# A change to a kernel

A Trainium2 kernel in raw Bass. Each change is traced through the code before it is run; then its result is given, and at the end why.

## The inputs

From the reference program:

~~~python
D_MODEL = 1024
BATCH = 1
SEQ = 256
DEPTH = 1
DEC_BATCH = 8
DEC_SEQ = 4
PAST_LEN = 1024
PAGE_SIZE = 128
ATT_HEAD_DIM = 64
ATT_WIDTH = D_MODEL // 2
ATT_HEADS = ATT_WIDTH // ATT_HEAD_DIM
DILATIONS = ((128, 1), (512, 4), (2048, 16))
MAX_WINDOW = 2048
ATT_BLOCK = 128
ROPE_DIM = ATT_HEAD_DIM // 4
ROPE_THETA = 500000.0
SSM_HEAD_DIM = 64
SSM_WIDTH = D_MODEL - ATT_WIDTH
SSM_HEADS = SSM_WIDTH // SSM_HEAD_DIM
SSM_GROUPS = 2
SSM_STATE = 128
CONV_WIDTH = 4
CONV_CH = SSM_WIDTH + 2 * SSM_GROUPS * SSM_STATE
SSM_CHUNK = 128
MIX_WIDTH = ATT_WIDTH + SSM_WIDTH
IN_WIDTH = 3 * ATT_WIDTH + SSM_WIDTH + SSM_HEADS + CONV_CH
N_MEM = 256
MEM_HEADS = 4
MEM_HEAD_DIM = 128
MEM_WIDTH = MEM_HEADS * MEM_HEAD_DIM
N_EXPERTS = 32
TOP_K = 4
D_FF = D_MODEL
SWIGLU_LIMIT = 7.0
SWIGLU_ALPHA = 1.702
MOE_BLOCK = 128
NORM_EPS = 1e-6
kernel_name = 'hymba_dilated_ssd_moe_decode_step'
~~~

The reference program's inputs, by name, type and shape:

~~~text
x_prompt: float32 [1, 256, 1024]
x_sample: float32 [8, 4, 1024]
cache_win_k: float32 [1, 8, 1024, 8, 64]
cache_win_v: float32 [1, 8, 1024, 8, 64]
state_conv: float32 [1, 8, 3, 1024]
state_ssm: float32 [1, 8, 8, 64, 128]
cache_mem_k: float32 [1, 8, 256, 4, 128]
cache_mem_v: float32 [1, 8, 256, 4, 128]
mem_prompt: float32 [1, 256, 1024]
norm_mix: float32 [1, 1024]
w_in: float32 [1, 1024, 3080]
q_gain: float32 [1, 64]
k_gain: float32 [1, 64]
conv_w: float32 [1, 4, 1024]
conv_b: float32 [1, 1024]
dt_bias: float32 [1, 8]
a_log: float32 [1, 8]
d_skip: float32 [1, 8]
ssm_out_gain: float32 [1, 512]
w_out: float32 [1, 1024, 1024]
norm_mem: float32 [1, 1024]
mem_in_gain: float32 [1, 1024]
w_mem_q: float32 [1, 1024, 512]
w_mem_k: float32 [1, 1024, 512]
w_mem_v: float32 [1, 1024, 512]
mem_q_gain: float32 [1, 128]
mem_k_gain: float32 [1, 128]
w_mem_o: float32 [1, 512, 1024]
norm_ffn: float32 [1, 1024]
w_router: float32 [1, 1024, 32]
b_router: float32 [1, 32]
w_gate_up: float32 [1, 32, 1024, 2048]
b_gate_up: float32 [1, 32, 2048]
w_down: float32 [1, 32, 1024, 1024]
b_down: float32 [1, 32, 1024]
~~~

## The kernel

This version passes the check below. Parts that the changes do not touch are left out, as marked.

~~~python
from contextlib import ExitStack
import concourse.bass as bass
import concourse.mybir as mybir
import numpy as np
F32 = mybir.dt.float32
I32 = mybir.dt.int32
U32 = mybir.dt.uint32
ALU = mybir.AluOpType
ACT = mybir.ActivationFunctionType
AX = mybir.AxisListType
P = 128
D = 1024
KT = D // P
SEQ = 256
NB = 8
NS = 4
NTS = NB * NS
PAST = 1024
NTOK = SEQ + NTS
ROWS = [P, P, NTS]
COL0 = [0, P, 2 * P]
AH, DH = 8, 64
SH, NST = 8, 128
MH, MD, NM = 4, 128, 256
NE, FF = 32, 1024
TOPK = 4
EPS = 1e-6
SLOTS = 64
# ... lines 29 to 74 left out
    step = row % NS
# ... lines 76 to 79 left out
        nk = np.arange(NTS)
# ... lines 81 to 106 left out
def build(nc, a, o, until=99):
# ... lines 108 to 111 left out
    with ExitStack() as ctx:
# ... lines 113 to 115 left out
        def sem(name):
            if name not in sems:
                sems[name] = ctx.enter_context(nc.semaphore(name))
            return sems[name]
        ring = sb("ring", [P, RING, UNIT])
        X = sb("X", [P, 3, D])
# ... lines 122 to 129 left out
        npass_i = sb("npass_i", [P, 1], I32)
        AR = 18800
        arena = sb("arena", [P, AR])
        PS = ctx.enter_context(nc.psum_tensor("PS", [P, 8, 512], F32))
        def cst(n):
            r, c, w = const_at[n]
            return CN[0:r, c:c + w]
        def rowp(n, rows=P):
            c, w = row_at[n]
            return RP[0:rows, c:c + w]
# ... lines 140 to 142 left out
        def ar(at, *dims):
            n = int(np.prod(dims))
            assert at + n <= AR, (at, dims)
            v = arena[:, at:at + n]
            if len(dims) == 1:
                return v
            names = "abcde"[:len(dims)]
            return v.rearrange("p (" + " ".join(names) + ") -> p " + " ".join(names),
                               **{names[i]: dims[i] for i in range(len(dims))})
# ... lines 152 to 167 left out
        ident = cst("ident")
        XN = ar(0, 3, D)
        hT = ar(3072, KT, NTOK)
# ... lines 171 to 180 left out
        UT = ar(16496, 8, NTOK)
        SC = ar(17000, D)
        QB = ar(0, 4, NB, NTS)
# ... lines 184 to 186 left out
        SCO = [ar(5376, 8, P), ar(3200, 8, SEQ)]
        PT = ar(13528, 2, 8, P)
        XB = ar(11008, 3, 768)
        XD = ar(1152, 3, 512)
        XDE = ar(2688, 3, 512)
        HT0 = ar(4224, 512)
        CM = ar(4736, 2, NB, NTS)
        SEG = ar(5376, SH, P)
# ... lines 195 to 200 left out
        BNM = ar(16496, 2, NB, P)
# ... lines 202 to 204 left out
        HMT = ar(5376, KT, NM)
# ... lines 206 to 208 left out
        MQ = ar(10496, 3, MH, MD)
        QMT = ar(12032, MH, NTOK)
        QMB = ar(13184, MH, NB, 32)
        SMM = ar(14208, MH, NM)
# ... lines 213 to 215 left out
        MP = ar(16256, 2, D)
# ... lines 217 to 219 left out
        BD = ar(7424, D)
# ... lines 221 to 225 left out
        SELW = ar(10464, 3, 2, SLOTS)
# ... lines 227 to 230 left out
        EROW = ar(12896, SLOTS)
        POSM = ar(12960, NE + 1, 3)
        GW = ar(13060, NE + 1, 3)
# ... lines 234 to 240 stand in the diff
        DTR = sm(56, 3, SH)
        DTA = sm(80, 3, SH)
        DTV = sm(104, 3, SH)
        ACU = sm(128, 3, SH)
# ... lines 245 to 251 left out
        NMX = sm(296, 3, 8)
        DEN = sm(320, 3, 8)
# ... lines 254 to 257 left out
        CNT = sm(428, 4)
# ... lines 259 to 263 left out
        def _(pe):
            mm = nc.tensor.matmul
            def transpose_rows(src, tiles, n0, free=None):
                for t in tiles:
                    pe.wait_ge(sem("rows_normed"), n0 + t + 1)
                    n = ROWS[t]
                    for k in range(KT):
                        bank, col = (2 * t + k // 4, k % 4 * P) if t < 2 else (4, k * n)
# ... lines 272 to 274 left out
            def loaded(name):
                u = U[name]
                pe.wait_ge(sem(f"slot{u % RING}_loaded"), 16 * slot_loads(u + 1, u % RING))
# ... lines 278 to 390 left out
            for p in range(4):
                last = mm(PS[:, 0, 64 + 8 * p:72 + 8 * p],
                          DREP[0:NTS, 2 * p:2 * p + 2, :].rearrange("p h d -> p (h d)"), cst("bsel"),
                          start=True, stop=True)
            last.then_inc(sem("cumulated"), 1)
# ... lines 396 to 407 stand in the diff
                if t:
# ... lines 409 to 418 left out
                for half in range(2):
# ... lines 420 to 431 stand in the diff
                        last = mm(PS[:, 7, g * 256:(g + 1) * 256], UT[:, 6 + g, P:2 * P],
                                  HT0[:, g * 256:(g + 1) * 256], start=True, stop=True)
                    last.then_inc(sem("y_carried_ready"), 1)
                if t == 2:
                    pe.wait_ge(sem("h0t_kept"), NB)
                    pe.wait_ge(sem("cm_ready"), 1)
                    for g in range(2):
                        for b in range(NB):
# ... lines 440 to 454 stand in the diff
            pe.wait_ge(sem("bnm_ready"), 1)
# ... lines 456 to 493 left out
                        pe.wait_ge(sem("y_kept"), 3)
# ... lines 495 to 534 left out
            def project_rows(lhs, nk, w_of, sem_out):
                for t in range(2):
                    for half in range(2):
                        w = w_of(half)
                        for k in range(nk):
                            last = mm(PS[:, 2 * t + half, :], lhs[:, k, t * P:(t + 1) * P], w(k),
# ... lines 541 to 554 stand in the diff
            for t in range(2):
                pe.wait_ge(sem("rows_normed"), 3 + t + 1)
# ... lines 557 to 581 left out
            for t in range(2):
# ... lines 583 to 598 stand in the diff
                for h in range(MH):
                    last = nc.tensor.transpose(PS[:, 3 + t, h * n:(h + 1) * n], MQ[0:n, t, h, :], ident[0:n, 0:n])
# ... lines 601 to 623 left out
            for g in range(2):
# ... lines 625 to 659 left out
                for h in range(MH):
                    last = mm(PS[:, 4, h * NTS + 16 * g:h * NTS + 16 * g + 16], MOM[:, h * P:(h + 1) * P],
# ... lines 662 to 673 stand in the diff
            for t in range(3):
                for k in range(KT):
                    last = mm(PS[0:ROWS[t], 5, t * NE:(t + 1) * NE], hT[:, k, COL0[t]:COL0[t] + ROWS[t]], WR[:, k, :],
# ... lines 677 to 679 left out
            for t in range(3):
                n = ROWS[t]
                for s in range(t + 1):
                    m = ROWS[s]
                    lhs = (cst("strict") if s == t else cst("ones"))[0:m, 0:n]
                    mm(PS[0:n, 6, t * NE:(t + 1) * NE], lhs, MSK[0:m, s, :], start=s == 0, stop=s == t)
            for s in range(3):
# ... lines 687 to 706 stand in the diff
                for k in range(KT):
                    for t in range(3):
                        m = ROWS[t]
                        last = mm(PS[:, 2, k * SLOTS:(k + 1) * SLOTS], XN[0:m, t, k * P:(k + 1) * P],
                                  SEL[0:m, t, :], start=t == 0, stop=t == 2)
                last.then_inc(sem("gathered"), 1)
            def scatter(n, t):
                pe.wait_ge(sem("scatter_added"), n + 1)
                for half in range(2):
                    r = slice(64 * half, 64 * half + 64)
# ... lines 717 to 722 stand in the diff
                gather(r * (NE + 1))
                with pe.Fori(0, NE) as e:
                    it = r * NE + e
# ... lines 726 to 728 left out
                    pe.wait_ge(sem("act_ready"), it + 1)
# ... lines 730 to 734 left out
                    for k in range(KT):
                        j = k // 2
                        if k % 2 == 0:
                            pe.wait_ge(sem(f"slot{j}_loaded"), 16 * slot_loads(front, j) + 16 + it * 16)
# ... lines 739 to 746 left out
                    pe.wait_ge(sem("y_rows_ready"), it + 1)
# ... lines 748 to 753 stand in the diff
                    last.then_inc(sem("act_turned"), 1)
                    scatter(3 * q + 1, 1)
                    pe.wait_ge(sem("at_ready"), it + 1)
                    for k in range(KT):
                        j = 4 + k // 4
                        if k % 4 == 0:
                            pe.wait_ge(sem(f"slot{j}_loaded"), 16 * slot_loads(front, j) + 16 + it * 16)
                        if k == 4:
                            scatter(3 * q + 2, 2)
                        w = slot(j, 4, D)
# ... lines 764 to 770 stand in the diff
                    pe.wait_ge(sem("selw_ready"), it + 1)
                    for t in range(3):
                        n = ROWS[t]
                        last = nc.tensor.transpose(PS[:, 3, COL0[t]:COL0[t] + n],
                                                   SELW[0:n, t].rearrange("p a s -> p (a s)"), ident[0:n, 0:n])
                    last.then_inc(sem("sw_turned"), 1)
# ... lines 777 to 781 left out
        def _(dve):
            v = nc.vector
            own, roots = [0], [0]
            def step(ins):
                own[0] += 1
                ins.then_inc(sem("dve_steps"), 1)
            def settle():
                dve.wait_ge(sem("dve_steps"), own[0])
            def bc(ap, axis, n):
                ap = ap.unsqueeze(axis)
                shape = list(ap.shape)
                shape[axis] = n
                return ap.to_broadcast(shape)
            def inverse_root(dst):
                roots[0] += 1
# ... lines 797 to 812 stand in the diff
                    dve.wait_ge(sem("rows_turned"), n0 + t + 1)
                    for b in range(2):
                        src = (PS[:, 2 * t + b, :] if t < 2 else PS[:, 4, 4 * b * n:4 * (b + 1) * n])
                        src = src.rearrange("p (k n) -> p k n", k=4)
                        dst = hT[:, 4 * b:4 * b + 4, COL0[t]:COL0[t] + n]
                        if gain is None:
                            ins = v.tensor_copy(dst, src)
                        else:
                            ins = v.tensor_tensor(dst, src, bc(colp(gain)[:, 4 * b:4 * b + 4], 2, n), ALU.mult)
                        if b:
                            ins.then_inc(sem("cols_ready"), 1)
# ... lines 824 to 832 left out
            def rope(x, n, heads, cos, sin, scratch):
# ... lines 834 to 843 left out
                return v.tensor_tensor(x2, t[2], t[3], ALU.add)
            step(v.memset(SSQ, 1.0))
            dve.wait_ge(sem("dve_steps"), 1)
# ... lines 847 to 853 stand in the diff
                dve.wait_ge(sem("proj_kept"), 3 + t)
                x = QK[:, t].rearrange("p j h d -> p (j h) d")
                head_norm(x, P, 2 * AH, DH, None, QSC)
# ... lines 857 to 954 left out
            for t in range(3):
# ... lines 956 to 961 left out
                dve.wait_ge(sem("y_within_ready"), t)
                seg = SEG[0:n, :, 0:n].rearrange("p (a h) q -> p a h q", a=2)
                src = PS[0:n, 4:6, 0:4 * n].rearrange("p a (h q) -> p a h q", h=4)
# ... lines 965 to 971 left out
                v.tensor_tensor(seg, seg, bc(STM[0:n, :, 0:n], 2, 4), ALU.mult).then_inc(sem("decay_ready"), 1)
# ... lines 973 to 986 left out
                dve.wait_ge(sem("y_within_ready"), t + 1)
                v.tensor_tensor(y, y, PS[0:n, 6, :], ALU.add).then_inc(sem("y_kept"), 1)
                dve.wait_ge(sem("y_kept"), t + 1)
                dve.wait_ge(sem("z_silu_ready"), t + 1)
                v.tensor_tensor(y, y, Z[0:n, t, :], ALU.mult).then_inc(sem("y_gated"), 1)
                if t < 2:
                    dve.wait_ge(sem("chunk_state_ready"), t + 1)
                    if t == 1:
# ... lines 995 to 1003 stand in the diff
            for n in range(8):
# ... lines 1005 to 1007 left out
                v.tensor_tensor(dst, dst, PS[:, 4 + n % 2, :].rearrange("p (b n) -> p b n", b=4),
                                ALU.add).then_inc(sem("h_updated"), 1)
# ... lines 1010 to 1021 left out
            for g in range(2):
# ... lines 1023 to 1027 left out
                v.tensor_tensor(SS[:, 640:672], PS[:, 7, P:P + NTS], cst(f"bias_new{g}"),
                                ALU.add).then_inc(sem("scores_s_kept"), 1)
# ... lines 1030 to 1038 left out
                step(v.tensor_scalar(HD, cst("head8"), RDEN[:, 2, g:g + 1], None, ALU.mult))
                settle()
                dve.wait_ge(sem("att_rows_ready"), g + 1)
# ... lines 1042 to 1066 stand in the diff
                    ins = v.tensor_tensor(HMT[:, 4 * b:4 * b + 4, t * P:(t + 1) * P],
                                          PS[:, 5 + b, :].rearrange("p (k n) -> p k n", k=4),
                                          bc(colp("mem_in_gain")[:, 4 * b:4 * b + 4], 2, P), ALU.mult)
                ins.then_inc(sem("hm_kept"), 1)
            dve.wait_ge(sem("mkv_kept"), 2)
# ... lines 1072 to 1078 stand in the diff
                dve.wait_ge(sem("mq_kept"), t + 1)
                head_norm(MQ[0:n, t], n, MH, MD, None, SMM[:, :, 0:MD])
                v.tensor_tensor(MQ[0:n, t], MQ[0:n, t], bc(rowp("mem_q_gain", n), 1, MH),
# ... lines 1082 to 1087 left out
            for i in range(2):
# ... lines 1089 to 1091 left out
                b0 = (6, 0)[i]
# ... lines 1093 to 1097 left out
            for g in range(2):
# ... lines 1099 to 1107 left out
                if g:
                    dve.wait_ge(sem("mo_ready"), 3)
# ... lines 1110 to 1117 stand in the diff
            step(v.memset(GW, 0.0))
            dve.wait_ge(sem("logits_ready"), 1)
# ... lines 1120 to 1143 left out
            v.tensor_reduce(MSK, OH4.rearrange("p t j e -> p t e j"), AX.X, ALU.add).then_inc(sem("routed"), 1)
# ... lines 1145 to 1147 left out
            v.tensor_reduce(GW[:, 0:NE, :].rearrange("p e t -> p t e"), OH4.rearrange("p t j e -> p t e j"), AX.X,
                            ALU.add).then_inc(sem("gw_ready"), 1)
            dve.wait_ge(sem("ranks_ready"), 1)
            pos = POSM[:, 0:NE, :].rearrange("p e t -> p t e")
# ... lines 1152 to 1158 stand in the diff
            settle()
            step(v.tensor_reduce(NPF, TS[:, 0:NPASS_MAX - 1], AX.X, ALU.add))
            settle()
            v.tensor_scalar(npass_i[:, 0:1], NPF, 1.0, None, ALU.add).then_inc(sem("npass_ready"), 1)
# ... lines 1163 to 1182 stand in the diff
                v.tensor_scalar(EROW[0:NE, :], cst("ones")[0:NE, 0:SLOTS], erow_of[0:NE, bass.ds(e, 1)], None,
                                ALU.mult).then_inc(sem("erow_ready"), 1)
            erow_of = CN[:, const_at["ident"][1]:const_at["ident"][1] + P]
            dve.wait_ge(sem("npass_ready"), 1)
            npass = dve.value_load(npass_i[0:1, 0:1], min_val=1, max_val=NPASS_MAX)
# ... lines 1188 to 1206 stand in the diff
                    v.tensor_scalar(U1, gu[:, :, :, 1], 7.0, -7.0, ALU.min, ALU.max).then_inc(sem("up_ready"), 1)
                    dve.wait_ge(sem("sigmoid_ready"), it + 1)
                    v.tensor_tensor(SG, SG, G1, ALU.mult).then_inc(sem("gated"), 1)
                    dve.wait_ge(sem("gated"), it + 1)
# ... lines 1211 to 1220 stand in the diff
                for t in range(3):
                    n = ROWS[t]
# ... lines 1223 to 1229 stand in the diff
            v.memset(OH4[:, 0, 0, 0:1], 0.0).then_inc(sem("x_final"), 1)
        @block.scalar
        def _(act):
            s = nc.scalar
            heads_rooted = [0]
            def root(dst, sums, width):
                s.activation(dst, sums, ACT.Sqrt, scale=1.0 / width, bias=cst("eps")[0:dst.shape[0], :]
                             ).then_inc(sem("roots_ready"), 1)
            def root_heads(rows, heads, width):
# ... lines 1239 to 1251 stand in the diff
                             accum_out=SSQ[0:n, t:t + 1]).then_inc(sem("y_squared"), 1)
# ... lines 1253 to 1259 stand in the diff
            act.wait_ge(sem("params_loaded"), 32)
            act.wait_ge(sem("small_cleared"), 1)
            s.activation(AEX, rowp("a_log"), ACT.Exp)
            for i in range(8):
# ... lines 1264 to 1267 left out
                s.copy(dst, PS[:, i, :]).then_inc(sem("proj_kept"), 1)
# ... lines 1269 to 1274 left out
            for m in range(8):
                bank = (2 + m) % 8
# ... lines 1277 to 1310 left out
            for i in range(2):
                nk = (i + 1) * P
                act.wait_ge(sem("max_ready"), i + 1)
                for h in range(8):
                    ins = s.activation(SCO[i][:, h, :], SCO[i][:, h, :], ACT.Exp, bias=NMX[:, i, h:h + 1],
# ... lines 1316 to 1325 left out
            for i in range(2):
                act.wait_ge(sem("probs_turned"), i + 1)
                banks = (2, 3, 5, 6)
                for j in range(i + 1):
                    for c in range(2):
                        ins = s.copy(PT[:, j, 4 * c:4 * c + 4, :],
                                     PS[:, banks[2 * j + c], :].rearrange("p (h q) -> p h q", h=4))
                ins.then_inc(sem("probs_kept"), 1)
# ... lines 1334 to 1340 left out
            s.activation(DECS, PS[:, 0, 64:96].rearrange("p (c b) -> p c b", c=4),
# ... lines 1342 to 1352 stand in the diff
                    act.wait_ge(sem("y_gated"), t)
# ... lines 1354 to 1359 left out
            s.copy(HOUT, PS[:, 2, :].rearrange("p (c n) -> p c n", c=4)).then_inc(sem("state_rows_kept"), 1)
            act.wait_ge(sem("h_added"), 8)
            for g in range(2):
# ... lines 1363 to 1368 left out
                s.activation(SS, SS, ACT.Exp, bias=NMX[:, 2, g:g + 1], scale=DH ** -0.5,
                             accum_out=DEN[:, 2, g:g + 1]).then_inc(sem("exp_ready"), 1)
                act.wait_ge(sem("probs_turned"), 3 + g)
                s.copy(PTS[:, 0:4, :], PS[:, 3, :].rearrange("p (j r) -> p j r", j=4))
                s.copy(PTS[:, 4, :], PS[:, 4, 0:P]).then_inc(sem("probs_s_kept"), 1)
                s.copy(PTS[0:NTS, 5, :], PS[0:NTS, 4, P:2 * P]).then_inc(sem("probs_s_kept"), 1)
            act.wait_ge(sem("att_s_ready"), 2)
# ... lines 1376 to 1390 stand in the diff
                       PS[:, 6 + t, :].rearrange("p (h n) -> p h n", h=MH)).then_inc(sem("mk_turned_kept"), 1)
# ... lines 1392 to 1398 stand in the diff
                act.wait_ge(sem("mq_turned"), t + 1)
                s.copy(QMT[:, :, t * P:(t + 1) * P],
# ... lines 1401 to 1407 left out
            for i in range(2):
# ... lines 1409 to 1411 left out
                for h in range(MH):
                    ins = s.activation(SMM[:, h, :], PS[:, (6, 0)[i] + h // 2, h % 2 * 256:(h % 2 + 1) * 256], ACT.Exp,
# ... lines 1414 to 1422 left out
            for g in range(2):
# ... lines 1424 to 1429 left out
                s.activation(SS2, PS[:, 6, 0:NM], ACT.Exp, bias=NMX[:, 0, 4 + g:5 + g], scale=MD ** -0.5,
                             accum_out=DEN[:, 0, 4 + g:5 + g]).then_inc(sem("exp_ready"), 1)
                act.wait_ge(sem("probs_turned"), 7 + g)
                s.copy(PTM[:, 0, 0:2, :], PS[:, 7, 0:256].rearrange("p (j r) -> p j r", j=2)
# ... lines 1434 to 1448 stand in the diff
            with act.Fori(0, npass) as r:
                keep_gathered(r * (NE + 1))
                with act.Fori(0, NE) as e:
                    it = r * NE + e
                    q = r * (NE + 1) + e
                    act.wait_ge(sem("gate_ready"), it + 1)
                    s.activation(SG, G1, ACT.Sigmoid, scale=1.702).then_inc(sem("sigmoid_ready"), 1)
                    keep_gathered(q + 1)
                    act.wait_ge(sem("act_turned"), it + 1)
# ... lines 1458 to 1464 stand in the diff
            g_ = nc.gpsimd
            def bc(ap, axis, n):
                ap = ap.unsqueeze(axis)
                shape = list(ap.shape)
                shape[axis] = n
                return ap.to_broadcast(shape)
# ... lines 1471 to 1511 left out
                    pool.wait_ge(sem("h0_turned"), NB)
# ... lines 1513 to 1548 left out
        def _(sp):
# ... lines 1550 to 1594 left out
            for u, name in enumerate(UNITS):
# ... lines 1596 to 1599 left out
                if name.startswith("mem"):
                    i = int(name[3:])
                    M = slot(name, 2, 4, MH * MD)
                    for j, kv in enumerate("kv"):
                        src = a["cache_mem_" + kv][0, 2 * i:2 * i + 2].rearrange("b (t p) h d -> p (b t) (h d)", p=P)
# ... lines 1605 to 1615 left out
            def load_expert(j, e):
                src = gu[e, j] if j < 4 else dn[e, j - 4]
                dst = slot(j, 2, 2 * FF) if j < 4 else slot(j, 4, D)
                if not isinstance(e, int):
                    src = (gu[bass.ds(e, 1), j] if j < 4 else dn[bass.ds(e, 1), j - 4]).rearrange("a p t n -> (a p) t n")
                sp.dma_start(dst, src).then_inc(sem(f"slot{j}_loaded"), 16)
            base = len(UNITS) - RING
            for j in range(RING):
# ... lines 1624 to 1626 left out
                sp.wait_ge(sem(freed[name][0]), freed[name][1])
                load_expert(j, 0)
            def next_expert(used, e):
                for j in range(RING):
                    if j == 3:
                        sp.wait_ge(sem("gate_up_ready"), used + 1)
                    elif j == 5:
                        sp.wait_ge(sem("down_ready"), used + 1)
                    else:
                        sp.wait_ge(sem("expert_units_used"), 4 * used + (j + 1 if j < 3 else 4))
# ... lines 1637 to 1642 stand in the diff
                    with sp.Fori(0, NE) as e:
                        next_expert(r * NE + e - 1, e)
            sp.wait_ge(sem("x_final"), 1)
            sp.dma_start(o["y_prompt"][0].rearrange("(t p) d -> p t d", p=P), X[:, 0:2, :]).then_inc(sem("rows_stored"), 16)
            sp.dma_start(o["y_sample"].rearrange("b t d -> (b t) d"), X[0:NTS, 2, :]).then_inc(sem("rows_stored"), 16)
            sp.wait_ge(sem("rows_stored"), 32)
            sp.wait_ge(sem("prompt_state_stored"), 16)
            sp.wait_ge(sem("window_stored"), 64)
            sp.wait_ge(sem("conv_stored"), 32)
            sp.wait_ge(sem("states_stored"), 16)
            sp.wait_ge(sem("mem_stored"), 32)
# ... lines 1654 to 1687 left out
~~~

## The check

Each version is built for the chip and then run in the instruction-level simulator with its race detector on. The run must end, and the outputs must be finite and agree with the reference within bounds. A version can fail by a data race, a semaphore race, a deadlock, NaN or inf, wrong values, a read of memory that it has not written, or a refusal by the build. The simulator fills memory that was never written with NaN and refuses most reads of bytes that still belong to an earlier tile.

## Change 1, to the kernel above

~~~diff
--- before.py
+++ after.py
@@ -234,7 +234,6 @@
         MSK = ar(13160, 3, NE)
         LG = ar(13256, 3, NE)
         OH4 = ar(13352, 3, TOPK, NE)
-        GWT = ar(13736, NTOK)
         SSQ = sm(0, 3)
         RS = sm(3, 3)
         SSH = sm(8, 48)
@@ -396,12 +395,13 @@
             loaded("h0")
             pe.wait_ge(sem("probs_kept"), 2)
             H0 = slot("h0", NB, 4, NST)
-            for b in range(NB):
-                if b >= 2:
-                    pe.wait_ge(sem("h0t_kept"), b - 1)
-                for p in range(4):
-                    last = nc.tensor.transpose(PS[:, 1 + b % 2, p * P:(p + 1) * P], H0[:, b, p, :], ident)
-                last.then_inc(sem("h0_turned"), 1)
+            def turn_states(b0, b1):
+                for b in range(b0, b1):
+                    if b >= 2:
+                        pe.wait_ge(sem("h0t_kept"), b - 1)
+                    for p in range(4):
+                        last = nc.tensor.transpose(PS[:, 1 + b % 2, p * P:(p + 1) * P], H0[:, b, p, :], ident)
+                    last.then_inc(sem("h0_turned"), 1)
             H0T = slot("scratch", NB, 512)
             for t in range(3):
                 n = ROWS[t]
@@ -420,12 +420,10 @@
                     last = mm(PS[0:n, 4 + half, 0:4 * n], cst("ones")[0:n, 0:n],
                               DTRI[0:n, 4 * half:4 * half + 4, 0:n], start=True, stop=True)
                 last.then_inc(sem("arow_ready"), 1)
-                pe.wait_ge(sem("decay_ready"), t + 1)
-                pe.wait_ge(sem("y_kept"), t)
-                for h in range(SH):
-                    last = mm(PS[0:n, 6, h * DH:(h + 1) * DH], SEG[0:n, h, 0:n], XD[0:n, t, h * DH:(h + 1) * DH],
-                              start=True, stop=True)
-                last.then_inc(sem("y_within_ready"), 1)
+                if t < 2:
+                    turn_states(4 * t, 4 * t + 4)
+                if t:
+                    pe.wait_ge(sem("y_kept"), t)
                 if t == 1:
                     pe.wait_ge(sem("state_ready"), 1)
                     for g in range(2):
@@ -440,15 +438,20 @@
                             last = mm(PS[0:NTS, 7, g * 256:(g + 1) * 256], CM[:, g, b, :],
                                       H0T[:, b, g * 256:(g + 1) * 256], start=b == 0, stop=b == NB - 1)
                     last.then_inc(sem("y_carried_ready"), 1)
+                pe.wait_ge(sem("decay_ready"), t + 1)
+                for h in range(SH):
+                    last = mm(PS[0:n, 6, h * DH:(h + 1) * DH], SEG[0:n, h, 0:n], XD[0:n, t, h * DH:(h + 1) * DH],
+                              start=True, stop=True)
+                last.then_inc(sem("y_within_ready"), 1)
                 if t < 2:
                     pe.wait_ge(sem("xde_ready"), 1)
-                    pe.wait_ge(sem("h0t_kept"), NB)
                     pe.wait_ge(sem("state_ready"), t)
                     for g in range(2):
-                        last = mm(PS[:, 1, g * 256:(g + 1) * 256], XB[:, t, 512 + g * P:512 + (g + 1) * P],
+                        last = mm(PS[:, 0, g * 256:(g + 1) * 256], XB[:, t, 512 + g * P:512 + (g + 1) * P],
                                   XDE[:, t, g * 256:(g + 1) * 256], start=True, stop=True)
                     last.then_inc(sem("chunk_state_ready"), 1)
             pe.wait_ge(sem("state_ready"), 2)
+            pe.wait_ge(sem("h0t_kept"), NB)
             for p in range(4):
                 last = nc.tensor.transpose(PS[:, 2, p * P:(p + 1) * P], HT0[:, p * P:(p + 1) * P], ident)
             last.then_inc(sem("state_rows_ready"), 1)
@@ -541,14 +544,16 @@
                                       start=k == 0, stop=k == nk - 1)
                         last.then_inc(sem(sem_out), 1)
                 for k in range(nk):
-                    for half in range(2):
-                        last = mm(PS[32 * half:32 * half + 32, 4, :], lhs[:, k, SEQ:NTOK], w_of(half)(k),
-                                  start=k == 0, stop=k == nk - 1, tile_position=(0, 32 * half))
+                    for c in range(4):
+                        last = mm(PS[32 * c:32 * c + 32, 4, 0:256], lhs[:, k, SEQ:NTOK],
+                                  w_of(c // 2)(k)[:, c % 2 * 256:(c % 2 + 1) * 256],
+                                  start=k == 0, stop=k == nk - 1, tile_position=(0, 32 * c))
                 last.then_inc(sem(sem_out), 1)
             def wout(half):
-                loaded(f"wout{half}")
                 w = slot(f"wout{half}", KT, 512)
                 return lambda k: w[:, k, :]
+            loaded("wout0")
+            loaded("wout1")
             pe.wait_ge(sem("mix_ready"), 1)
             pe.wait_ge(sem("y_turned_kept"), 3)
             project_rows(mixT, 8, wout, "mixed_ready")
@@ -583,16 +588,21 @@
                 for h in range(MH):
                     last = nc.tensor.transpose(PS[:, 6 + t, h * P:(h + 1) * P], MK[:, t, h, :], ident)
                 last.then_inc(sem("mk_turned"), 1)
-            pe.wait_ge(sem("residual_ready"), 1)
+            pe.wait_ge(sem("residual_ready"), 3)
             transpose_rows(XN, (0, 1, 2), 5)
             pe.wait_ge(sem("cols_ready"), 6)
             loaded("wmq")
             w = slot("wmq", KT, 512)
-            for t in range(3):
+            for t in range(2):
                 for k in range(KT):
-                    last = mm(PS[0:ROWS[t], t, :], hT[:, k, COL0[t]:COL0[t] + ROWS[t]], w[:, k, :],
+                    last = mm(PS[:, t, :], hT[:, k, COL0[t]:COL0[t] + ROWS[t]], w[:, k, :],
                               start=k == 0, stop=k == KT - 1)
                 last.then_inc(sem("mq_ready"), 1)
+            for k in range(KT):
+                for h in range(MH):
+                    last = mm(PS[32 * h:32 * h + 32, 2, 0:MD], hT[:, k, SEQ:NTOK], w[:, k, h * MD:(h + 1) * MD],
+                              start=k == 0, stop=k == KT - 1, tile_position=(0, 32 * h))
+            last.then_inc(sem("mq_ready"), 1)
             for t in range(3):
                 n = ROWS[t]
                 pe.wait_ge(sem("mq_normed"), t + 1)
@@ -662,12 +672,12 @@
                               cst("token16"), start=True, stop=True)
                 last.then_inc(sem("mo_ready"), 1)
             def wmo(half):
-                loaded("wmo")
                 w = slot("wmo", MH, D)
                 return lambda k: w[:, k, half * 512:(half + 1) * 512]
             pe.wait_ge(sem("mo_kept"), 3)
+            loaded("wmo")
             project_rows(OT, MH, wmo, "mixed_ready")
-            pe.wait_ge(sem("residual_ready"), 2)
+            pe.wait_ge(sem("residual_ready"), 6)
             transpose_rows(XN, (0, 1, 2), 8)
             pe.wait_ge(sem("cols_ready"), 9)
             pe.wait_ge(sem("router_loaded"), 16)
@@ -687,20 +697,7 @@
                 m = ROWS[s]
                 last = mm(PS[:, 6, 96:128], cst("ones")[0:m, :], MSK[0:m, s, :], start=s == 0, stop=s == 2)
             last.then_inc(sem("ranks_ready"), 1)
-            pe.wait_ge(sem("gw_ready"), 1)
-            for t in range(3):
-                n = ROWS[t]
-                last = nc.tensor.transpose(PS[0:NE, 7, COL0[t]:COL0[t] + n], GW[0:n, 0:NE, t], ident[0:n, 0:n])
-            last.then_inc(sem("sw_turned"), 1)
-            pe.wait_ge(sem("gwt_kept"), 1)
             pe.wait_ge(sem("expert_biases_loaded"), 32)
-            for t in range(3):
-                for half in range(2):
-                    bank = 2 * t + half
-                    last = mm(PS[0:ROWS[t], bank, :], GWT[0:NE, COL0[t]:COL0[t] + ROWS[t]],
-                              BD[0:NE, half * 512:(half + 1) * 512], start=True, stop=True)
-            last.then_inc(sem("gathered"), 1)
-            pe.wait_ge(sem("scatter_added"), 1)
             front = len(UNITS)
             def gather(n):
                 pe.wait_ge(sem("sel_ready"), n + 1)
@@ -717,6 +714,7 @@
                     last = mm(PS[:, 6 + half, :], SW[r, t * P:(t + 1) * P], YB[r, :],
                               start=True, stop=True)
                 last.then_inc(sem("scattered"), 1)
+            pe.wait_ge(sem("npass_ready"), 1)
             npass = pe.value_load(npass_i[0:1, 0:1], min_val=1, max_val=NPASS_MAX)
             with pe.Fori(0, npass) as r:
                 pe.wait_ge(sem("sw_cleared"), r + 1)
@@ -748,6 +746,9 @@
                     pe.wait_ge(sem("sw_ready"), it + 1)
                     scatter(3 * q, 0)
                     gather(q + 1)
+                    for half in range(2):
+                        mm(PS[64 * half:64 * half + 64, 5, :], EROW[0:NE, :], BD[0:NE, half * 512:(half + 1) * 512],
+                           start=True, stop=False, tile_position=(0, 64 * half))
                     pe.wait_ge(sem("act_ready"), it + 2)
                     for c in range(4):
                         last = nc.tensor.transpose(PS[:, 4, c * P:(c + 1) * P], AC[:, c * P:(c + 1) * P], ident)
@@ -764,7 +765,7 @@
                         for half in range(2):
                             last = mm(PS[64 * half:64 * half + 64, 5, :], AT[:, k % 4, 64 * (k // 4):64 * (k // 4) + 64],
                                       w[:, k % 4, half * 512:(half + 1) * 512],
-                                      start=k == 0, stop=k == KT - 1, tile_position=(0, 64 * half))
+                                      start=False, stop=k == KT - 1, tile_position=(0, 64 * half))
                         if k == 3:
                             last.then_inc(sem("expert_units_used"), 1)
                     last.then_inc(sem("down_ready"), 1)
@@ -797,16 +798,15 @@
                 dve.wait_ge(sem("roots_ready"), roots[0])
                 step(v.reciprocal(dst, dst))
                 settle()
-            def norm_rows(src, tiles, gain=None):
-                inverse_root(RS[:, 0:len(tiles)])
-                for t in tiles:
-                    n = ROWS[t]
-                    if gain is None:
-                        ins = v.tensor_scalar(XN[0:n, t, :], src[0:n, t, :], RS[0:n, t:t + 1], None, ALU.mult)
-                    else:
-                        ins = v.scalar_tensor_tensor(XN[0:n, t, :], src[0:n, t, :], RS[0:n, t:t + 1], gain[0:n],
-                                                     ALU.mult, ALU.mult)
-                    ins.then_inc(sem("rows_normed"), 1)
+            def norm_rows(src, t, gain=None):
+                n = ROWS[t]
+                inverse_root(RS[0:n, t:t + 1])
+                if gain is None:
+                    ins = v.tensor_scalar(XN[0:n, t, :], src[0:n, t, :], RS[0:n, t:t + 1], None, ALU.mult)
+                else:
+                    ins = v.scalar_tensor_tensor(XN[0:n, t, :], src[0:n, t, :], RS[0:n, t:t + 1], gain[0:n],
+                                                 ALU.mult, ALU.mult)
+                ins.then_inc(sem("rows_normed"), 1)
             def keep_columns(n0, gain=None):
                 for t in range(3):
                     n = ROWS[t]
@@ -847,7 +847,8 @@
             v.memset(small[:, 8:512], 0.0).then_inc(sem("small_cleared"), 1)
             dve.wait_ge(sem("consts_loaded"), 16)
             dve.wait_ge(sem("params_loaded"), 32)
-            norm_rows(X, (0, 1, 2))
+            for t in range(3):
+                norm_rows(X, t)
             keep_columns(0, "norm_mix")
             dve.wait_ge(sem("small_cleared"), 1)
             for t in range(2):
@@ -995,9 +996,9 @@
                         h3 = HT0.rearrange("p (h d) -> p h d", h=SH)
                         step(v.tensor_tensor(h3, h3, bc(DEC1, 2, DH), ALU.mult))
                         settle()
-                        v.tensor_tensor(HT0, HT0, PS[:, 1, :], ALU.add).then_inc(sem("state_ready"), 1)
+                        v.tensor_tensor(HT0, HT0, PS[:, 0, :], ALU.add).then_inc(sem("state_ready"), 1)
                     else:
-                        v.tensor_copy(HT0, PS[:, 1, :]).then_inc(sem("state_ready"), 1)
+                        v.tensor_copy(HT0, PS[:, 0, :]).then_inc(sem("state_ready"), 1)
                         dve.wait_ge(sem("state_ready"), 1)
             dve.wait_ge(sem("h0_scaled"), 4)
             H0 = slot("h0", NB, 4, NST)
@@ -1042,25 +1043,29 @@
                 v.tensor_tensor(SS[:, 0:512].rearrange("p (h d) -> p h d", h=AH),
                                 PS[:, 1, :].rearrange("p (h d) -> p h d", h=AH), bc(HD, 2, DH),
                                 ALU.mult).then_inc(sem("att_rows_kept"), 1)
-            def add_rows(n0, count):
-                for t in range(2):
+            def add_rows(n0, t):
+                if t < 2:
                     for half in range(2):
                         dve.wait_ge(sem("mixed_ready"), n0 + 2 * t + half + 1)
                         x = X[:, t, half * 512:(half + 1) * 512]
-                        step(v.tensor_tensor(x, x, PS[:, 2 * t + half, :], ALU.add))
-                dve.wait_ge(sem("mixed_ready"), n0 + 5)
-                for half in range(2):
-                    x = X[0:NTS, 2, half * 512:(half + 1) * 512]
-                    ins = v.tensor_tensor(x, PS[32 * half:32 * half + 32, 4, :], x, ALU.add)
-                    if not half:
-                        step(ins)
+                        ins = v.tensor_tensor(x, x, PS[:, 2 * t + half, :], ALU.add)
+                        if not half:
+                            step(ins)
+                else:
+                    dve.wait_ge(sem("mixed_ready"), n0 + 5)
+                    for c in range(4):
+                        x = X[0:NTS, 2, c * 256:(c + 1) * 256]
+                        ins = v.tensor_tensor(x, PS[32 * c:32 * c + 32, 4, 0:256], x, ALU.add)
+                        if c < 3:
+                            step(ins)
                 ins.then_inc(sem("residual_ready"), 1)
-                dve.wait_ge(sem("residual_ready"), count)
-                settle()
-            add_rows(0, 1)
+                settle()
+            for t in range(3):
+                add_rows(0, t)
             dve.wait_ge(sem("att_s_ready"), 2)
             dve.wait_ge(sem("mem_loaded"), 16)
-            norm_rows(MP, (0, 1))
+            for t in range(2):
+                norm_rows(MP, t)
             for t in range(2):
                 dve.wait_ge(sem("hm_turned"), t + 1)
                 for b in range(2):
@@ -1072,7 +1077,8 @@
             x = MK.rearrange("p t h d -> p (t h) d")
             head_norm(x, P, 8, MD, None, SMM.rearrange("p h (a d) -> p (h a) d", a=2))
             v.tensor_tensor(x, x, bc(rowp("mem_k_gain"), 1, 8), ALU.mult).then_inc(sem("mk_normed"), 1)
-            norm_rows(X, (0, 1, 2))
+            for t in range(3):
+                norm_rows(X, t)
             keep_columns(3, "norm_mem")
             for t in range(3):
                 n = ROWS[t]
@@ -1110,8 +1116,11 @@
                 v.tensor_tensor(MOM.rearrange("p (h d) -> p h d", h=MH),
                                 PS[:, 2, :].rearrange("p (h d) -> p h d", h=MH), bc(HD[:, 0:MH], 2, MD),
                                 ALU.mult).then_inc(sem("att_rows_kept"), 1)
-            add_rows(5, 2)
-            norm_rows(X, (0, 1, 2), rowp("norm_ffn"))
+            for t in range(3):
+                add_rows(5, t)
+                if t:
+                    norm_rows(X, t - 1, rowp("norm_ffn"))
+            norm_rows(X, 2, rowp("norm_ffn"))
             keep_columns(6)
             step(v.memset(LG, 0.0))
             step(v.memset(POSM, -1.0))
@@ -1152,7 +1161,8 @@
             step(v.scalar_tensor_tensor(pos[:, 0:2], MSK[:, 0:2], -1024.0,
                                         PS[:, 6, 0:64].rearrange("p (t e) -> p t e", t=2), ALU.mult, ALU.add))
             step(v.scalar_tensor_tensor(pos[0:NTS, 2], MSK[0:NTS, 2], -1024.0, PS[0:NTS, 6, 64:96], ALU.mult, ALU.add))
-            step(v.tensor_reduce(CNT[:, 0:1], PS[:, 6, 96:128], AX.X, ALU.max))
+            v.tensor_reduce(CNT[:, 0:1], PS[:, 6, 96:128], AX.X, ALU.max).then_inc(sem("scatter_added"), 1)
+            dve.wait_ge(sem("scatter_added"), 1)
             settle()
             step(v.tensor_scalar(POSM[:, 0:NE, :], POSM[:, 0:NE, :], 1024.0, None, ALU.add))
             step(v.tensor_scalar(TS[:, 0:NPASS_MAX - 1], cst("thr"), CNT[:, 0:1], None, ALU.is_lt))
@@ -1163,20 +1173,11 @@
             v.memset(YB, 0.0).then_inc(sem("y_rows_ready"), 1)
             v.memset(SW, 0.0).then_inc(sem("sw_ready"), 1)
             v.memset(AC, 0.0).then_inc(sem("act_ready"), 1)
-            dve.wait_ge(sem("gathered"), 1)
-            for t in range(3):
-                for half in range(2):
-                    n = ROWS[t]
-                    x = X[0:n, t, half * 512:(half + 1) * 512]
-                    ins = v.tensor_tensor(x, x, PS[0:n, 2 * t + half, :], ALU.add)
-                    if 2 * t + half < 5:
-                        step(ins)
-            ins.then_inc(sem("scatter_added"), 1)
-            settle()
-            dve.wait_ge(sem("scatter_added"), 1)
+            settle()
             dve.wait_ge(sem("gw_ready"), 1)
             def select(n, e):
-                dve.wait_ge(sem("gathered"), n + 1)
+                if n is not None:
+                    dve.wait_ge(sem("gathered"), n)
                 v.tensor_tensor(SEL, bc(cst("iota64"), 1, 3), bc(POSM[:, bass.ds(e, 1), :].rearrange("p a t -> p (a t)"), 2, SLOTS),
                                 ALU.is_equal).then_inc(sem("sel_ready"), 1)
             def expert_row(e):
@@ -1188,19 +1189,12 @@
             with dve.Fori(0, npass) as r:
                 dve.wait_ge(sem("sw_ready"), r * NE + 1)
                 v.memset(SW, 0.0).then_inc(sem("sw_cleared"), 1)
-                select(r * (NE + 1), 0)
+                select(None, 0)
                 expert_row(0)
                 with dve.Fori(0, NE) as e:
                     it = r * NE + e
                     q = r * (NE + 1) + e
                     select(q + 1, e + 1)
-                    dve.wait_ge(sem("sw_turned"), it + 1)
-                    posb = bc(bc(POSM[:, bass.ds(e, 1), :].rearrange("p a t -> p (a t)"), 2, 2), 3, SLOTS)
-                    gwb = bc(bc(GW[:, bass.ds(e, 1), :].rearrange("p a t -> p (a t)"), 2, 2), 3, SLOTS)
-                    v.tensor_tensor(SELW, bc(bc(cst("iota64"), 1, 2), 1, 3), posb,
-                                    ALU.is_equal).then_inc(sem("selw_compared"), 1)
-                    dve.wait_ge(sem("selw_compared"), it + 1)
-                    v.tensor_tensor(SELW, SELW, gwb, ALU.mult).then_inc(sem("selw_ready"), 1)
                     dve.wait_ge(sem("gate_up_ready"), it + 1)
                     gu = PS[:, 0:2, :].rearrange("p b (c two) -> p b c two", two=2)
                     v.tensor_scalar(G1, gu[:, :, :, 0], 7.0, None, ALU.min).then_inc(sem("gate_ready"), 1)
@@ -1211,10 +1205,17 @@
                     dve.wait_ge(sem("up_ready"), it + 1)
                     v.scalar_tensor_tensor(AC, U1.rearrange("p b c -> p (b c)"), 1.0, SG.rearrange("p b c -> p (b c)"),
                                            ALU.add, ALU.mult).then_inc(sem("act_ready"), 1)
-                    expert_row(e + 1)
+                    posb = bc(bc(POSM[:, bass.ds(e, 1), :].rearrange("p a t -> p (a t)"), 2, 2), 3, SLOTS)
+                    gwb = bc(bc(GW[:, bass.ds(e, 1), :].rearrange("p a t -> p (a t)"), 2, 2), 3, SLOTS)
+                    v.tensor_tensor(SELW, bc(bc(cst("iota64"), 1, 2), 1, 3), posb,
+                                    ALU.is_equal).then_inc(sem("selw_compared"), 1)
+                    dve.wait_ge(sem("selw_compared"), it + 1)
+                    v.tensor_tensor(SELW, SELW, gwb, ALU.mult).then_inc(sem("selw_ready"), 1)
                     for t in range(3):
                         n = ROWS[t]
                         dve.wait_ge(sem("scattered"), 3 * q + t + 1)
+                        if t == 1:
+                            expert_row(e + 1)
                         x = X[0:n, t, :].rearrange("p (b c) -> p b c", b=2)
                         v.tensor_tensor(x, x, PS[0:n, 6:8, :], ALU.add).then_inc(sem("scatter_added"), 1)
                 last = 3 * (r * (NE + 1) + NE)
@@ -1223,7 +1224,7 @@
                     dve.wait_ge(sem("scattered"), last + t + 1)
                     x = X[0:n, t, :].rearrange("p (b c) -> p b c", b=2)
                     v.tensor_tensor(x, x, PS[0:n, 6:8, :], ALU.add).then_inc(sem("scatter_added"), 1)
-                dve.wait_ge(sem("gathered"), (r + 1) * (NE + 1) + 1)
+                dve.wait_ge(sem("gathered"), (r + 1) * (NE + 1))
                 v.tensor_scalar(POSM, POSM, float(SLOTS), None, ALU.subtract).then_inc(sem("slots_moved"), 1)
                 dve.wait_ge(sem("slots_moved"), r + 1)
                 dve.wait_ge(sem("scatter_added"), last + 4)
@@ -1239,13 +1240,14 @@
                 heads_rooted[0] += 1
                 act.wait_ge(sem("head_squares_ready"), heads_rooted[0])
                 root(SSH[0:rows, 0:heads], SSH[0:rows, 0:heads], width)
-            def square_rows(src, tiles, scratch, n0):
-                for t in tiles:
-                    n = ROWS[t]
-                    s.activation(scratch[0:n, t, :], src[0:n, t, :], ACT.Square,
-                                 accum_out=SSQ[0:n, t:t + 1]).then_inc(sem("rows_squared"), 1)
-                act.wait_ge(sem("rows_squared"), n0 + len(tiles))
-                root(RS[:, 0:len(tiles)], SSQ[:, 0:len(tiles)], D)
+            rows_squared = [0]
+            def square_rows(src, t):
+                n = ROWS[t]
+                rows_squared[0] += 1
+                s.activation(XN[0:n, t, :], src[0:n, t, :], ACT.Square,
+                             accum_out=SSQ[0:n, t:t + 1]).then_inc(sem("rows_squared"), 1)
+                act.wait_ge(sem("rows_squared"), rows_squared[0])
+                root(RS[0:n, t:t + 1], SSQ[0:n, t:t + 1], D)
             def square_y(t):
                 n = ROWS[t]
                 s.activation(Z[0:n, t, :], Y[0:n, t, :], ACT.Square,
@@ -1253,7 +1255,8 @@
             act.wait_ge(sem("dve_steps"), 1)
             act.wait_ge(sem("x_loaded"), 32)
             act.wait_ge(sem("consts_loaded"), 16)
-            square_rows(X, (0, 1, 2), XN, 0)
+            for t in range(3):
+                square_rows(X, t)
             act.wait_ge(sem("conv_state_turned"), 1)
             s.copy(XS[:, :, :, 0:3], PS[:, 5, 0:192].rearrange("p (m b i) -> p m b i", m=8,
                                                                b=NB)).then_inc(sem("conv_state_kept"), 1)
@@ -1342,11 +1345,12 @@
                          ACT.Exp).then_inc(sem("ssd_exps_ready"), 1)
             H0T = slot("scratch", NB, 512)
             act.wait_ge(sem("proj_ready"), 9)
-            for b in range(NB):
-                act.wait_ge(sem("h0_turned"), b + 1)
-                s.copy(H0T[:, b, :], PS[:, 1 + b % 2, :]).then_inc(sem("h0t_kept"), 1)
-            for t in range(3):
-                n = ROWS[t]
+            for t in range(3):
+                n = ROWS[t]
+                if t < 2:
+                    for b in range(4 * t, 4 * t + 4):
+                        act.wait_ge(sem("h0_turned"), b + 1)
+                        s.copy(H0T[:, b, :], PS[:, 1 + b % 2, :]).then_inc(sem("h0t_kept"), 1)
                 act.wait_ge(sem("seg_ready"), t + 1)
                 s.activation(SEG[0:n, :, 0:n], SEG[0:n, :, 0:n], ACT.Exp).then_inc(sem("seg_exp_ready"), 1)
                 if t:
@@ -1376,15 +1380,17 @@
             s.copy(mixT[:, 0:4, SEQ:NTOK],
                    PS[:, 0, 0:P].rearrange("p (c n) -> p c n", c=4)).then_inc(sem("mix_ready"), 1)
             act.wait_ge(sem("mem_loaded"), 16)
-            square_rows(MP, (0, 1), XN, 3)
+            for t in range(2):
+                square_rows(MP, t)
             for n in range(4):
                 act.wait_ge(sem("mkv_ready"), n + 1)
                 dst = MK[:, n % 2].rearrange("p h d -> p (h d)") if n < 2 else MV[:, n % 2, :]
                 s.copy(dst, PS[:, (5, 6, 7, 5)[n], :]).then_inc(sem("mkv_kept"), 1)
             root_heads(P, 8, MD)
-            act.wait_ge(sem("residual_ready"), 1)
             act.wait_ge(sem("hm_turned"), 2)
-            square_rows(X, (0, 1, 2), XN, 5)
+            for t in range(3):
+                act.wait_ge(sem("residual_ready"), t + 1)
+                square_rows(X, t)
             for t in range(2):
                 act.wait_ge(sem("mk_turned"), t + 1)
                 s.copy(MKT[:, :, t * P:(t + 1) * P],
@@ -1392,7 +1398,12 @@
             for t in range(3):
                 n = ROWS[t]
                 act.wait_ge(sem("mq_ready"), t + 1)
-                s.copy(MQ[0:n, t].rearrange("p h d -> p (h d)"), PS[0:n, t, :]).then_inc(sem("mq_kept"), 1)
+                if t < 2:
+                    s.copy(MQ[0:n, t].rearrange("p h d -> p (h d)"), PS[0:n, t, :]).then_inc(sem("mq_kept"), 1)
+                else:
+                    for h in range(MH):
+                        ins = s.copy(MQ[0:n, t, h, :], PS[32 * h:32 * h + 32, 2, 0:MD])
+                    ins.then_inc(sem("mq_kept"), 1)
             for t in range(3):
                 root_heads(ROWS[t], MH, MD)
             for t in range(2):
@@ -1434,15 +1445,14 @@
                        ).then_inc(sem("mprobs_kept"), 1)
             act.wait_ge(sem("mo_ready"), 4)
             s.copy(OT[:, :, SEQ:NTOK], PS[:, 4, 0:P].rearrange("p (h n) -> p h n", h=MH)).then_inc(sem("mo_kept"), 1)
-            act.wait_ge(sem("residual_ready"), 2)
             act.wait_ge(sem("rows_turned"), 6)
-            square_rows(X, (0, 1, 2), XN, 8)
+            for t in range(3):
+                act.wait_ge(sem("residual_ready"), 4 + t)
+                square_rows(X, t)
             act.wait_ge(sem("top_ready"), 1)
             s.activation(TOPW, TOPW, ACT.Exp).then_inc(sem("top_exp_ready"), 1)
-            act.wait_ge(sem("sw_turned"), 1)
-            s.copy(GWT[0:NE, :], PS[0:NE, 7, 0:NTOK]).then_inc(sem("gwt_kept"), 1)
             def keep_gathered(n):
-                act.wait_ge(sem("gathered"), n + 2)
+                act.wait_ge(sem("gathered"), n + 1)
                 s.copy(XT, PS[:, 2, :].rearrange("p (k s) -> p k s", k=KT)).then_inc(sem("xt_ready"), 1)
             act.wait_ge(sem("npass_ready"), 1)
             npass = act.value_load(npass_i[0:1, 0:1], min_val=1, max_val=NPASS_MAX)
@@ -1458,7 +1468,7 @@
                     s.copy(AT, PS[:, 4, :].rearrange("p (c n) -> p c n", c=4)).then_inc(sem("at_ready"), 1)
                     act.wait_ge(sem("down_ready"), it + 1)
                     s.copy(YB, PS[:, 5, :]).then_inc(sem("y_rows_ready"), 1)
-                    act.wait_ge(sem("sw_turned"), it + 2)
+                    act.wait_ge(sem("sw_turned"), it + 1)
                     s.copy(SW[:, 0:NTOK], PS[:, 3, 0:NTOK]).then_inc(sem("sw_ready"), 1)
         @block.gpsimd
         def _(pool):
@@ -1637,6 +1647,7 @@
                     load_expert(j, e)
             with sp.Fori(1, NE) as e:
                 next_expert(e - 1, e)
+            sp.wait_ge(sem("npass_ready"), 1)
             npass = sp.value_load(npass_i[0:1, 0:1], min_val=1, max_val=NPASS_MAX)
             with sp.If(npass > 1):
                 with sp.Fori(1, npass) as r:
~~~

### Trace

1. Diff in order.
- GWT dropped. State transposes (banks 1 and 2) become `turn_states`, called at t=0 and t=1.
- y_carried moves ahead of the `decay_ready` wait. chunk_state moves from bank 1 to bank 0, and `h0t_kept` NB is awaited before the HT0 transposes.
- The sample rows of project_rows go into four 32-partition groups of bank 4, and mq tile 2 into four groups of bank 2. `loaded` calls are hoisted.
- `residual_ready` counts per tile, 3 then 6. The up-front down-bias pass is removed; a bias matmul into bank 5 per expert replaces it. `npass_ready` waits are added on PE and SP.
- DVE: norm_rows and add_rows per tile; `scatter_added` 1 comes from the CNT reduce; select counts drop by one; SELW moves after AC; expert_row moves to t==1.
- ACT: square_rows per tile, h0 copies split, mq copies split, `gathered` and `sw_turned` counts drop by one.

2. Do the split state transposes deadlock? At t=0 PE issues b=0 and 1, then waits `h0t_kept` 1 and 2. ACT at t=0 copies b=0..3 before its `seg_ready` 1 wait, and PE's `arow_ready` increment precedes turn_states. At t=1, b=4..7 wait `h0t_kept` 3..6. Values 3 and 4 come from t=0; 5 and 6 need ACT past `seg_ready` 1, for which DVE has arow from t=0. ACT's `y_gated` wait sits after the copies of its trip. No printed wait closes a cycle.

3. Pool waits `h0_turned` NB, now reached only at t=1, while PE at t=0 waits `xde_ready` 1. If Pool produced XDE after that wait, PE would stop. The producer is in left-out lines; `h0_scaled` 4, awaited after DVE's chunk loop, is the printed consumer of scaled H0. This stays a residual risk.

4. Bank 0 at t=0: ACT reads columns 64..95 for DECS before its h0 copies. PE passed `h0t_kept` 2 at b=3, so that read is complete (ScalarE is strict FIFO). At t=1 the write waits `state_ready` 1, incremented by DVE's copy out of bank 0. The later bank 2 transposes wait `h0t_kept` 8, which covers the b=7 copy. Further bank 0 readers may stand in left-out lines.

5. y_carried into bank 7 no longer follows `decay_ready` t+1. For t=1 it needs `y_kept` 1 and `state_ready` 1; for t=2, `y_kept` 2, `h0t_kept` 8 and `cm_ready`. `y_kept` t covers the previous bank 7 addition if that addition precedes `y_kept` in DVE. Whether the STM source sits in bank 7 is in left-out lines. y_within at bank 6 still has both `y_kept` t and `decay_ready` t+1.

6. Four column groups: c=0..3 write partitions 32c..32c+31, columns 0..255 of bank 4. Four groups are open at once with start at k=0, but the Trainium skill's PSUM page says a first matmul clears bits only in the bank and quadrants it writes, so none clears another's. Weight slice for c=3 is half 1, columns 256..511, and DVE adds it to X columns 768..1023. Matches. For mq, h=3 writes partitions 96..127 and ACT copies it to MQ[0:32,2,3,:]; the `mq_kept` increment is on the last of four copies. Counts 1, 2, 3 still match.

7. Residual counts: three per add phase. PE waits 3 before transposing into banks 0..4, and 6 in the second. ACT waits t+1, then 4+t. DVE dropped its own `residual_ready` wait: is X read by norm_rows before the last add landed? inverse_root waits a root that ACT issues only after that tile's `residual_ready`, so it is ordered. Second phase: DVE does add 0, add 1, norm 0, add 2, norm 1, norm 2; ACT's root for tile 0 needs only 4. No cycle.

8. RS and XN per tile: ACT writes column t, DVE inverts column t. Reuse of column 0 for X after MP is behind `hm_turned` 2, which follows `rows_normed`; for FFN it is behind `rows_turned` 6. `square_rows` no longer roots rows 32..127 of RS column 2, and the tile 2 reader takes [0:32]. Root order in memory phase: MP0, MP1, heads, X0..X2 on both engines.

9. Gather counts, r=0: select(None,0) gives `sel_ready` 1, gather(0) gives `gathered` 1, keep_gathered(0) waits 1. At e=0 select(1,1) waits 1. At e=31, q=31, gather(32) gives 33, and the pass ends by waiting (r+1)*33 = 33. Pass 1 select(None,0) is therefore safe. The first SEL write follows `ranks_ready`, so earlier PE reads are complete.

10. `scatter_added`: CNT gives 1; scatter(n) waits n+1; pass end waits last+4 = 96+4 = 100, and increments are 1+33*3 = 100. `gw_ready` removed from PE remains on DVE. PE's npass load now waits `npass_ready` 1.

11. SELW overwrite at it: DVE has passed `gate_up_ready` it+1, and PE issued the transposes of it-1 before that gate/up work, in program order. Bank 3 reuse: PE waits `sw_ready` it+1, which for it=1 is ACT's copy of it=0. ACT waits `sw_turned` it+1 = 1 at it=0. Matches without the removed increment.

12. Bias matmul: bank 5 write follows `y_rows_ready` it+1, meaning YB copied from bank 5 of it-1 (at it=0 the logits were consumed before routing). EROW [32 x 64] with BD [32 x 512] gives 64 rows at partitions 0 or 64, the same columns as the down matmuls, which use start=False and add on set bits. EROW rewrite now waits `scattered` 3q+2 from scatter(3q+1), issued after the bias matmuls. The EROW ready wait itself is in left-out lines (726 to 728 or near), before which EROW already served the expert loop. Does PE's next expert deadlock on erow? DVE releases it after scatter 1, which needs only `act_ready`; no.

13. Values: every slot receives the bias, but empty slots carry zero SW weight, so the sum equals weight times bias per selected token. Each position hits one pass only. BD spans 7424..8447 and is now read during the loop; neighbours 221 to 225 are left out, SELW starts at 10464, and YB, SW and AC were already cleared while BD could be read. XT, AT, G1, U1 and SG addresses are not printed.

14. Weighing: every printed count closes. The riskiest new access is the per-expert use of EROW and BD into bank 5, closed by expert_row under `if t == 1` after `scattered` 3q+2 and by `y_rows_ready`. Open risks are the unprinted bank 7 and bank 0 readers, and the XDE producer. The forecast is a pass.

Verdict before the run: it passes the check (chance of passing: 75 in 100).

### Result

The version passed the check.

## Why change 1 passed

A near version read memory that it had not written, or went out of bounds:

~~~text
RuntimeError: Attempt to read data for sbuf tensor npass_i (id: 16) accessed memory that's uninitialized
~~~

From that version to this one:

~~~diff
--- before.py
+++ after.py
@@ -715,4 +715,5 @@
                               start=True, stop=True)
                 last.then_inc(sem("scattered"), 1)
+            pe.wait_ge(sem("npass_ready"), 1)
             npass = pe.value_load(npass_i[0:1, 0:1], min_val=1, max_val=NPASS_MAX)
             with pe.Fori(0, npass) as r:
@@ -1647,4 +1648,5 @@
             with sp.Fori(1, NE) as e:
                 next_expert(e - 1, e)
+            sp.wait_ge(sem("npass_ready"), 1)
             npass = sp.value_load(npass_i[0:1, 0:1], min_val=1, max_val=NPASS_MAX)
             with sp.If(npass > 1):
~~~

The place that could have broken is PE's `value_load` of `npass_i`. DVE writes `npass_i` after the ranks matmuls, at the `.then_inc(sem("npass_ready"), 1)`. Before the change, PE waited `scatter_added` 1 shortly before the load. DVE gave that increment only after its bias additions, which come after the `npass_i` write in its stream, so PE was protected without naming `npass_ready`.

The change removes that PE wait. It also moves the first `scatter_added` increment to the CNT reduce, which comes before the `npass_i` write. The remaining printed waits ahead of the load, such as `expert_biases_loaded`, do not cover the write. The added `pe.wait_ge(sem("npass_ready"), 1)` restores the order.

The near version lacks that wait and the SP one, and the simulator reports a read of uninitialized `npass_i`. The message names no engine; the PE load is the likely one. SP reads only after `next_expert` waits met from inside PE's expert loop. PE enters that loop behind `sw_cleared`, which DVE gives after its own `npass_ready` wait. The SP wait therefore appears redundant in the printed lines; omitting it alone was not run.

The deciding rule comes from the code and the message: a register load from SBUF that another engine writes needs a wait that can be met only after the write, directly or through another engine's increments.

On a chip. No chip run of this version is shown, and a pass in the simulator leaves that open.

The trace in hindsight. The forecast was right. Step 10 holds the deciding line, "PE's npass load now waits `npass_ready` 1", but never says that the removed `scatter_added` 1 wait used to order this load. Step 14 names EROW and BD as the riskiest access instead.

Step 12 is false in "which needs only `act_ready`": scatter(3q+1) also waits `scatter_added` 3q+2. DVE gives that after its tile 0 addition, before it waits `scattered` 3q+2, so no cycle forms.

Steps 3, 4, 5, 12 and 13 rested partly on left-out lines: the XDE producer, other bank 0 and bank 7 accesses, the EROW ready wait and the arena neighbours. The pass settles these doubts for the simulator only.

To carry over. When a change removes a wait or moves the increment that meets it, list every later read on that engine, register loads such as `value_load` included, that relied on it only indirectly, and find the line that now orders each one after its writer.
